# A change to a kernel

A Trainium2 kernel in Tile. Each change is traced through the code before it is run; then its result is given, and at the end why.

## The inputs

From the reference program:

~~~python
D_MODEL = 1024
BATCH = 1
SEQ = 256
DEPTH = 1
SB_HEADS = 8
SB_HEAD_DIM = 64
MLA_HEADS = 8
QK_NOPE_DIM = 64
QK_ROPE_DIM = 32
V_HEAD_DIM = 64
Q_LORA_RANK = 256
KV_LORA_RANK = 128
SB_WIDTH = SB_HEADS * SB_HEAD_DIM
MLA_WIDTH = MLA_HEADS * V_HEAD_DIM
D_MIX = SB_WIDTH + MLA_WIDTH
IN_COLS = 3 * SB_WIDTH + Q_LORA_RANK + KV_LORA_RANK + QK_ROPE_DIM
D_FF = 2816
CONV_WIDTH = 3
PLE_DIM = 256
Q_BLOCK = 128
ROPE_THETA = 10000.0
NORM_EPS = 1e-6
MAX_POS_OFFSET = 4096
CHUNK = 64
D_MIX_2 = D_MODEL
C_CONV = D_MIX_2 // 4
CONV_WIDTH_2 = 31
N_HEADS = 8
HEAD_DIM = 64
D_ATT = N_HEADS * HEAD_DIM
D_Q_LAT = 256
D_KV_LAT = 128
IDX_HEADS = 8
IDX_DIM = 64
TOPK_MAX = 256
C_POOL = D_MIX_2 // 4
POOL_WINDOWS = (2, 4, 8, 16)
POOL_GROUP = C_POOL // 4
N_GROUPS = 4
EXPERTS_PER_GROUP = 8
N_EXPERTS = N_GROUPS * EXPERTS_PER_GROUP
D_EXPERT = 512
MOE_BLOCK = 128
EPS = 1e-6
IN_SPLITS = (C_CONV, C_CONV, D_Q_LAT, D_KV_LAT, IDX_HEADS * IDX_DIM, IDX_DIM, IDX_HEADS, C_POOL)
def setup_inputs(seed=0):
    out = dict(first_inputs(seed))
    for name, value in second_inputs(seed + 1).items():
        if name != "x":
            out[name + "_2"] = value
    return out
def setup_inputs(seed=0):
    import zlib
    import numpy as np
    out = dict(_drawn_inputs(seed))
    spreads = {}
    factors = {'conv_b': 6.183,
     'g_ple_gate': 5.526,
     'b_ple_gate': 8.0,
     'norm1_g_2': 8.0,
     'conv_b_2': 52.749,
     'conv_ln_g_2': 8.0,
     'conv_ln_b_2': 50.986,
     'q_norm_g_2': 8.0,
     'kv_norm_g_2': 8.0,
     'w_uq_2': 3.159,
     'w_uk_2': 3.061,
     'pool_scale_2': 5.623,
     'norm2_g_2': 5.33,
     'router_g_b_2': 8.0,
     'router_e_b_2': 8.0}
    for name, (base, spread) in spreads.items():
        noise = np.random.default_rng([zlib.crc32(name.encode()), seed]).standard_normal(out[name].shape)
        drawn = base * np.exp(spread * noise) if base else spread * noise
        out[name] = __import__('jax').numpy.asarray(drawn.astype(out[name].dtype))
    for name, factor in factors.items():
        out[name] = (out[name] * factor).astype(out[name].dtype)
    return out
~~~

## The kernel

This version passes the check below. Parts that the changes do not touch are left out, as marked.

~~~python
import math
from contextlib import ExitStack
import numpy as np
import concourse.bass as bass
import concourse.tile as tile
from concourse import mybir
from concourse._compat import with_exitstack
F32 = mybir.dt.float32
F32R = mybir.dt.float32r
BF16 = mybir.dt.bfloat16
I32 = mybir.dt.int32
AF = mybir.ActivationFunctionType
# ... lines 13 to 16 left out
P = 128
D = 1024
KC = D // P
SEQ = 256
NB = SEQ // P
# ... lines 22 to 34 left out
def block_pair_kernel(ctx, tc, A, out, dbg=None):
    nc = tc.nc
    V, S, G, T = nc.vector, nc.scalar, nc.gpsimd, nc.tensor
    ctx.enter_context(tc.manual_schedule(engines={PE}))
    def pool(name, bufs=1, stack=ctx, **kw):
        return stack.enter_context(tc.tile_pool(name=name, bufs=bufs, **kw))
    cp = pool("const")
    psp = pool("ps", 8, space=PSUM)
    xp = pool("xp")
    sm = pool("sm", 4)
# ... lines 45 to 53 stand in the diff
    tabled = {"set": None, "users": []}
    def act_set(name):
        ins = S.preload_act_table_set(name).ins
        for u in tabled["users"]:
            tc.add_manual_dep(ins, u.name, NOSYNC, reason="table set")
        tabled["set"], tabled["users"] = ins, []
    def act(dst, src, func, **kw):
        ins = S.activation(dst, src, func, **kw).ins
        if func not in ANY_SET:
            tc.add_manual_dep(ins, tabled["set"].name, NOSYNC, reason="table set")
            tabled["users"].append(ins)
    TB = [slice(b * P, (b + 1) * P) for b in range(NB)]
    def bank(name):
        return psp.tile([P, 512], F32, tag="b", name=name)
    def tmp(name, cols=D, dt=F32):
        return tp.tile([P, D], dt, tag="t", name=name)[:, :cols]
    def small(name, cols=1, dt=F32):
        return sm.tile([P, cols], dt, tag=f"s{cols}", name=name)
    def load(dst, src):
        return nc.sync.dma_start(dst, src)
    def rows_of(src, n, parts=P, off=0):
        return bass.AP(tensor=src.tensor, offset=src.offset + off, ap=[[0, parts], [1, n]])
    def bct(name):
        return bcp.tile([P, D], F32, tag="bc", name=name)
    def row_bc(src, n=D, name="bc"):
        t = bct(name)
# ... lines 80 to 82 left out
        if dbg is not None and name in dbg:
# ... lines 84 to 90 left out
    G.iota(jp, pattern=[[1, P]], base=0, channel_multiplier=-1)
    ident = cp.tile([P, P], F32, name="ident")
    V.tensor_scalar(ident, jp, 0.0, None, op0=ALU.is_equal)
# ... lines 94 to 104 left out
    V.tensor_scalar(cbias, jp, 0.0, NEG, op0=ALU.is_gt, op1=ALU.mult)
    def rsq(ms, name, cols=1):
# ... lines 107 to 114 left out
    def meansq(src, n, name):
        ss = small(f"ss_{name}")
        cols = src.shape[-1]
# ... lines 118 to 120 left out
    def evac_split(dst, src):
        S.copy(dst[0], src)
        V.tensor_sub(dst[1], src, dst[0].bitcast(F32))
    def pair_tile(name):
        return (ap_.tile([P, KC, SEQ], F32R, tag="ah", name=name + "_h"),
                ap_.tile([P, KC, SEQ], F32R, tag="al", name=name + "_l"))
    def norm_y(xb, gain, name, add=None, dst=None):
        r = rsq([meansq(xb[:, h], D, f"{name}{i}") for i, h in enumerate(H2)], name)
        y = dst if dst is not None else tmp(f"y_{name}")
        for h in H2:
# ... lines 131 to 134 left out
            if add is not None:
                V.tensor_add(y[:, h], y[:, h], add[:, h])
        return y
    def to_T(y, dst, b, name):
        for q in range(2):
            pt = bank(f"pt_{name}_{q}")
            for i in range(4):
                T.transpose(pt[:, i * P:(i + 1) * P], y[:, (4 * q + i) * P:(4 * q + i + 1) * P], ident)
            evac_split([d[:, 4 * q:4 * q + 4, TB[b]] for d in dst], pt.rearrange("p (c t) -> p c t", c=4))
    def mm3(o, l, r, start, stop):
        T.matmul(o, l[0], r[0], start=start, stop=False, skip_group_check=True)
        T.matmul(o, l[0], r[1], start=False, stop=False, skip_group_check=True)
        T.matmul(o, l[1], r[0], start=False, stop=stop, skip_group_check=True)
# ... lines 148 to 155 stand in the diff
                v = v.rearrange("p (a b c) -> p a b c", a=shape[0], b=shape[1])
            vs.append(v)
        if gain is None:
            S.copy(vs[0], raw)
            V.tensor_sub(vs[1], raw, vs[0].bitcast(F32))
        else:
            act(vs[0], raw, AF.Copy, scale=gain)
# ... lines 163 to 169 stand in the diff
        return v
    def raw_rows(w2d, r0, nr, name):
        n = w2d.shape[1]
        v = raw_tile(name)[:, :nr * n].rearrange("p (k n) -> p k n", k=nr)
        load(v, w2d[r0 * P:(r0 + nr) * P, :].rearrange("(k p) n -> p k n", p=P))
        return v
    def tok_unit(raw, n, outs, hT, name):
        half = [split(raw[:, 4 * q:4 * q + 4, :], f"{name}_{q}", (4, n)) for q in range(2)]
        for b in range(NB):
            for k in range(KC):
                mm3(outs[b], [t[:, k, TB[b]] for t in hT], [t[:, k % 4, :] for t in half[k // 4]], k == 0, k == KC - 1)
    def ch_unit(raw, o, hT, name, n=P):
        w = split(raw, name, (KC, n))
        for k in range(KC):
            mm3(o, [t[:, k, :] for t in w], [t[:, k, :] for t in hT], k == 0, k == KC - 1)
    def row_unit(w, l, accs, first, last):
        for n in range(2):
            mm3(accs[n], l, [t[:, H2[n]] for t in w], first, last)
# ... lines 188 to 191 left out
    at = ExitStack()
    atp = pool("att", 1, at)
    wk = pool("attw", 2, at)
    def w2k(n, name):
        return wk.tile([P, 512], F32, tag="w2k", name=name)[:, :n]
    def w1a(n, name):
        return wk.tile([P, SEQ], F32, tag="w1a", name=name, bufs=6)[:, :n]
# ... lines 199 to 202 left out
        raw = raw_cols(w_in, 256 * u, 256, f"r_qk{u}")
# ... lines 204 to 212 left out
        raw = raw_cols(w_in, 1024 + 256 * u, 256, f"r_v{u}")
# ... lines 214 to 221 left out
    for nm, n in (("g_grp_sb", 4), ("g_grp_mla", 4), ("conv_b_2", 2), ("conv_ln_g_2", 2), ("conv_ln_b_2", 2),
                  ("pool_scale_2", 2), ("c_2", 8), ("g_ple_gate", 8)):
# ... lines 224 to 228 left out
    pt = bank("pcols")
    T.transpose(pt[:, :P], rows, ident)
    cols = cp.tile([P, P], F32, name="cols")
    V.tensor_copy(cols, pt[:, :P])
    def cv(nm, i, ps=slice(0, P)):
        return cols[ps, col[nm] + i:col[nm] + i + 1]
# ... lines 235 to 241 left out
        for g_ in range(4):
# ... lines 243 to 245 left out
    def mod_tile(r, k):
        if k == 0:
            mbank[r] = bank(f"mod{r}")
        t_ = raw_tile(f"r_mod{r}{k}")
        load(t_, A["mod_w_2"][0, k * P:(k + 1) * P, 2048 * r:2048 * r + 2048])
        for g_ in range(4):
            T.matmul(mbank[r][32 * g_:32 * g_ + 32, :], cond[:, k:k + 1].to_broadcast([P, 32]),
                     t_[:, 512 * g_:512 * g_ + 512], start=(k == 0), stop=(k == KC - 1), skip_group_check=True)
        if k == KC - 1:
            V.tensor_add(mrow[:, r, :], mbank[r], mrow[:, r, :])
            if r != 1:
                nm, p0 = (A["norm1_g_2"], 64) if r == 0 else (A["norm2_g_2"], 0)
# ... lines 258 to 264 left out
        for _ in range(n):
            if mod_todo:
                mod_tile(*mod_todo.pop(0))
    def mod_bc(t_, r, g0, name):
        for i in range(2):
            g_ = g0 + i
            o = bank(f"mb_{name}{i}")
            T.matmul(o, ones[32 * g_:32 * g_ + 1, :], mrow[32 * g_:32 * g_ + 1, r, :], start=True, stop=True)
            S.copy(t_[:, H2[i]], o)
        return t_
# ... lines 275 to 289 left out
        V.tensor_scalar(n_, n_, MAGIC, None, op0=ALU.add)
        V.tensor_scalar(n_, n_, MAGIC, None, op0=ALU.subtract)
# ... lines 292 to 295 left out
        V.tensor_scalar(r_, r_, shift, math.pi, op0=ALU.add, op1=ALU.min)
# ... lines 297 to 311 left out
        G.affine_select(v, v, pattern=[[0, 2], [1, P]], compare_op=ALU.is_gt, fill=0.0, base=0, channel_multiplier=-1)
    zb, spt, aw, ob = {}, {}, {}, {}
    def sb_z(h):
        c, rs = h // 2, slice(64 * (h % 2), 64 * (h % 2) + 64)
# ... lines 316 to 318 left out
        t_ = wk.tile([P, 384], F32, tag="sbt", name=f"sbt{h}", bufs=5)
        act(t_, z[:, :384], AF.Abs)
        act(t_, t_, AF.Exp, scale=-1.0)
        act(t_, t_, AF.Ln, bias=1.0)
# ... lines 323 to 333 left out
    def sb_pv(h):
        c, rs = h // 2, slice(64 * (h % 2), 64 * (h % 2) + 64)
# ... lines 336 to 347 left out
    def sb_ss(c, ssg):
        for b in range(NB):
            T.matmul(ssg[:, b:b + 1], sb_sq[c][:, TB[b]], mean512, start=(c == 0 and b == 0), stop=(c == 3),
                     skip_group_check=True)
# ... lines 352 to 357 left out
        raw = raw_cols(w_in, 1536 + c0, n, f"r_lat{i}")
# ... lines 359 to 364 left out
    def lat_norm(b):
# ... lines 366 to 371 left out
        for i in range(1, 4):
            G.tensor_copy(ln[:, 384 + 32 * i:416 + 32 * i], ln[:, 384:416])
        lnt[b] = ln
    def lat_T(b):
        pt = bank(f"plat{b}")
        for i in range(4):
            T.transpose(pt[:, i * P:(i + 1) * P], lnt[b][:, i * P:(i + 1) * P], ident)
        evac_split([t[:, :, TB[b]] for t in qlT], pt[:, 0:256].rearrange("p (c t) -> p c t", c=2))
        evac_split([t[:, TB[b]] for t in kvT], pt[:, 256:384])
        V.tensor_copy(krT[:, TB[b]], pt[:, 384:])
    qnT = atp.tile([P, 4, SEQ], F32, name="qnT")
    qrT = atp.tile([P, 2, SEQ], F32, name="qrT")
    knT = atp.tile([P, 4, SEQ], F32, name="knT")
    vm = [atp.tile([P, 512], F32, name=f"vm{b}") for b in range(NB)]
    mw = {}
# ... lines 387 to 394 stand in the diff
            S.copy(hv, src[:, :, 0:64])
            V.tensor_sub(lv, src[:, :, 0:64], hv.bitcast(F32))
            for n in range(2):
                s4 = src[:, 4 * n:4 * n + 4, 64:96].rearrange("p (m r) d -> p r m d", r=2)
                hv, lv = [t[:, k, n * P:(n + 1) * P].rearrange("p (r m d) -> p r m d", r=2, m=2) for t in wqr]
                S.copy(hv, s4)
                V.tensor_sub(lv, s4, hv.bitcast(F32))
        mw["qn"], mw["qr"] = wqn, wqr
# ... lines 403 to 409 left out
    def mla_qr(b):
        o = bank(f"pqr{b}")
        for k in range(2):
            mm3(o[:, :256], [t[:, k, TB[b]] for t in qlT], [t[:, k, :] for t in mw["qr"]], k == 0, k == 1)
        qr = qrt[b] = w1a(256, f"qr{b}")
        rope(qr.rearrange("p (h d) -> p h d", d=ROPE), o[:, :256].rearrange("p (h d) -> p h d", d=ROPE), b, 8, f"q{b}")
    def mla_qrT(b):
        pt = bank(f"pqrT{b}")
        for n in range(2):
            T.transpose(pt[:, n * P:(n + 1) * P], qrt[b][:, n * P:(n + 1) * P], ident)
        V.tensor_copy(qrT[:, :, TB[b]], pt[:, :256].rearrange("p (n t) -> p n t", n=2))
# ... lines 421 to 433 left out
    def heads_of(i):
        par, m = i // 2, i % 2
# ... lines 436 to 439 left out
    def scores(b, q, k, name, rope_q=None, rope_k=None):
        n = (b + 1) * P
        ps_ = [bank(f"sc_{name}{i}") for i in range(4)]
        for h in range(8):
            par, c = h % 2, h // 2
            rs = slice(64 * par, 64 * par + 64)
            T.matmul(score_at(ps_, h, n), q[rs, c, TB[b]], k(rs, c, n), start=(c // 2 == 0), stop=(rope_q is None),
                     skip_group_check=True)
        if rope_q is not None:
            for h in range(8):
                par, c = h % 2, h // 2
                rs = slice(64 * par + 32 * (c % 2), 64 * par + 32 * (c % 2) + 32)
                T.matmul(score_at(ps_, h, n), rope_q[rs, c // 2, TB[b]], rope_k[rs, :n], start=False, stop=True,
                         skip_group_check=True)
        return ps_
    def es_tiles(b, name):
        return [tmp(f"{name}{i}").rearrange("p (h k) -> p h k", h=8 // (b + 1)) for i in range(b + 1)]
    def softmax(ps_, b, scale, bias, ess, name):
# ... lines 458 to 475 left out
        nm = small(f"nm_{name}", 8)
# ... lines 477 to 486 left out
    def att_T(ess, b, pts, name):
        for kb in range(b + 1):
            for g_ in range(2):
                pt = bank(f"ppt_{name}{kb}{g_}")
# ... lines 491 to 587 left out
        raw = raw_rows(w_o, 2 * u, 2, f"r_wo{u}")
# ... lines 589 to 614 left out
        raw = raw_rows(w_o, 2 * u, 2, f"r_wo{u}")
        wo += [wo_chunk(2 * u + j, raw[:, j, :]) for j in range(2)]
    def residual(xb, fh, gain, name):
        t_ = tmp(f"res_{name}")
        ms = [meansq(f, D, f"{name}{i}") for i, f in enumerate(fh)]
        for h, f in zip(H2, fh):
            V.tensor_mul(t_[:, h], f, gain[:, h])
        r = rsq(ms, name)
        for h in H2:
            V.scalar_tensor_tensor(xb[:, h], t_[:, h], r, xb[:, h], op0=ALU.mult, op1=ALU.add)
# ... lines 625 to 627 left out
    for b in range(NB):
        acc = [bank(f"mxb{b}{n}") for n in range(2)]
        for c in range(4, 8):
            row_unit(wo[c - 4], [t[:, c, TB[b]] for t in mixT], acc, c == 4, c == 7)
            if c == 5:
                rgm.append(mla_ss(sqs[b], b))
        r = rgm[b]
        m = mixA[b]
        for n in range(2):
            V.scalar_tensor_tensor(m[:, H2[n]], acc[n], r, m[:, H2[n]], op0=ALU.mult, op1=ALU.add)
        residual(x[b], [m[:, h] for h in H2], g_post, f"mix{b}")
        dump("x1", b, x[b])
        if b == 0:
            hF = pair_tile("hF")
            y0 = norm_y(x[0], g_ffn, "nf0")
    y1 = norm_y(x[1], g_ffn, "nf1")
    F(3)
    to_T(y0, hF, 0, "nf0")
# ... lines 646 to 652 stand in the diff
        pt = bank(f"pp{b}")
        for i in range(2):
            T.transpose(pt[:, i * P:(i + 1) * P], pb[:, i * P:(i + 1) * P], ident)
        evac_split([t[:, :, TB[b]] for t in plT], pt[:, :256].rearrange("p (c t) -> p c t", c=2))
    w_up = A["w_up"][0]
    w_down = A["w_down"][0]
    ft = ExitStack()
    fw = pool("ffn", 2, ft)
    fcols = fw.tile([P, 4, 44], F32, name="fcols", bufs=1)
    for i in range(2):
        rw_ = tmp(f"frows{i}", P)
        if i == 0:
            load(rw_[:88, :], A["conv_w"][0, 0:2].rearrange("k (c p) -> (k c) p", p=P))
        else:
            load(rw_[:44, :], A["conv_w"][0, 2:3].rearrange("k (c p) -> (k c) p", p=P))
            load(rw_[44:88, :], A["conv_b"].rearrange("o (c p) -> (o c) p", p=P))
        pt = bank(f"pf{i}")
        T.transpose(pt[:, :88], rw_[:88, :], ident[:88, :88])
        V.tensor_copy(fcols[:, 2 * i:2 * i + 2, :], pt[:, :88].rearrange("p (k c) -> p k c", k=2))
    act_set("gelu_apprx_tanh_and_others")
    down = [[bank(f"dn{b}{n}") for n in range(2)] for b in range(NB)]
    acts, wds = {}, {}
    def conv3(u, ch, name):
        t_ = fw.tile([P, SEQ], F32, tag="cv", name=f"cv_{name}", bufs=4)
        act(t_, u, AF.Identity, bias=fcols[:, 3, ch:ch + 1], scale=fcols[:, 2, ch:ch + 1])
# ... lines 678 to 688 left out
        G.tensor_tensor(a_, gt, vl, op=ALU.mult)
# ... lines 690 to 721 left out
    raw = raw_rows(A["w_ple"][0], 0, 2, "r_ple")
# ... lines 723 to 737 left out
    def gate_unit(k, b):
        if k not in wg:
            if k % 2 == 0:
                raw = raw_rows(A["w_ple_gate"][0], k, 2, f"r_pg{k}")
                wg["raw"] = raw
            wg[k] = split(wg["raw"][:, k % 2, :], f"w_pg{k}", (D,), gain=cv("g_ple_gate", k))
        row_unit(wg[k], [t[:, k, TB[b]] for t in hP], acc[b], k == 0, k == KC - 1)
    for k in range(KC + LAG):
        if k < KC:
# ... lines 747 to 751 left out
    hZ = pair_tile("hZ")
    G1 = mod_bc(bct("G1"), 0, 2, "G1")
    SH1 = None
    for b in range(NB):
        t_ = tmp(f"pg{b}")
        for n in range(2):
            V.tensor_add(t_[:, H2[n]], acc[b][n], b_pg[:, H2[n]])
            act(t_[:, H2[n]], t_[:, H2[n]], AF.Sigmoid)
            V.tensor_mul(t_[:, H2[n]], t_[:, H2[n]], eb[b][:, H2[n]])
        residual(x[b], [t_[:, h] for h in H2], g_pp, f"ple{b}")
        dump("x3", b, x[b])
        if b == 0:
            SH1 = mod_bc(bct("SH1"), 0, 0, "SH1")
# ... lines 765 to 773 stand in the diff
    def w2k2(name):
        return wk.tile([P, 2, SEQ], F32, tag="w2kb", name=name, bufs=4)
    lnT = bp.tile([P, 3, SEQ], F32, name="lnT")
    wi = bp.tile([P, NB, 8], F32, name="wi")
    qiT = bp.tile([P, 4, SEQ], F32, name="qiT")
    kiT = bp.tile([P, SEQ], F32, name="kiT")
    lns = {}
    raw = raw_tile("r_ckv")[:, :KC * 200].rearrange("p (k n) -> p k n", k=KC)
    load(raw[:, :, 0:128], w_in2[:, 768:896].rearrange("(k p) n -> p k n", p=P))
    load(raw[:, :, 128:200], w_in2[:, 1408:1480].rearrange("(k p) n -> p k n", p=P))
    kvo = bank("kvo")
    ch_unit(raw[:, :, 128:200], kvo[:72, SEQ:], hZ, "w_kiwi", n=72)
    ch_unit(raw[:, :, 0:128], kvo[:, 0:SEQ], hZ, "w_ckv")
    S.copy(kiT[0:64, :], kvo[0:64, SEQ:])
    V.tensor_copy(kiT[64:128, :], kvo[0:64, SEQ:])
    wiT = w1k("wiT")
# ... lines 790 to 796 stand in the diff
        raw = raw_cols(w_in2, 896 + 256 * u, 256, f"r_qi{u}")
        for j in range(2):
            c = 2 * u + j
# ... lines 800 to 805 stand in the diff
        T.transpose(pkv[:, 256 + 8 * b:264 + 8 * b], wiT[64:72, TB[b]], ident[64:72, 64:72])
        V.tensor_copy(wi[:, b, :], pkv[:, 256 + 8 * b:264 + 8 * b])
    def ln_in(b):
        kv = pkv[:, b * P:(b + 1) * P]
        rq = rsq([meansq(cqb[b][:, 0:256], 256, f"cq{b}")], f"cq{b}")
        rk = rsq([meansq(kv, P, f"ckv{b}")], f"ckv{b}")
        ln = lns[b] = wk.tile([P, 384], F32, tag="ln", name=f"ln2_{b}", bufs=2)
        V.scalar_tensor_tensor(ln[:, 0:256], cqb[b][:, 0:256], rq, gq2[:, 0:256], op0=ALU.mult, op1=ALU.mult)
        V.scalar_tensor_tensor(ln[:, 256:384], kv, rk, gq2[:, 256:384], op0=ALU.mult, op1=ALU.mult)
    def ln_out(b):
        po = bank(f"pln{b}")
        for i in range(3):
            T.transpose(po[:, i * P:(i + 1) * P], lns[b][:, i * P:(i + 1) * P], ident)
        S.copy(lnT[:, :, TB[b]], po[:, 0:384].rearrange("p (c t) -> p c t", c=3))
    idx_scale = 512.0 ** -0.5
    selb = {}
    def index_scores(b):
        n = (b + 1) * P
        ps_ = scores(b, qiT, lambda rs, c, n: kiT[rs, :n], f"ix{b}")
        acc = w1k(f"ixa{b}")[:, :n]
        first = True
        for i in range(4):
            r_ = w2k2(f"ixr{b}{i}")
            act(r_[:, :, :n], ps_[i][:, :2 * n].rearrange("p (a k) -> p a k", a=2), AF.Relu)
            for a, h in enumerate(heads_of(i)):
                w_ = wi[:, b, h:h + 1]
                if first:
                    V.tensor_scalar(acc, r_[:, a, :n], w_, None, op0=ALU.mult)
                else:
                    V.scalar_tensor_tensor(acc, r_[:, a, :n], w_, acc, op0=ALU.mult, op1=ALU.add)
                first = False
        V.tensor_scalar(acc, acc, idx_scale, None, op0=ALU.mult)
        V.memset(acc[0:64, n - 64:n], NEG)
        for r in range(8):
            m8 = small(f"m8_{b}{r}", 8)
            V.max(m8, acc)
# ... lines 842 to 850 stand in the diff
    PAD = CONV2 - 1
    ub = [bank("pval"), bank("pgate")]
    for i in range(2):
        raw = raw_cols(w_in2, 256 * i, 256, f"r_cv{i}")
        for j in range(2):
            ch_unit(raw[:, :, j * P:(j + 1) * P], ub[i][:, j * SEQ:(j + 1) * SEQ], hZ, f"w_cv{i}{j}")
    upad = wk.tile([P, 2, PAD + SEQ], F32, name="upad")
    G.memset(upad[:, :, 0:PAD], 0.0)
    sg = w2k2("sg")
    act(sg, ub[1].rearrange("p (c t) -> p c t", c=2), AF.Sigmoid)
# ... lines 861 to 871 stand in the diff
        ch_unit(raw[:, :, j * P:(j + 1) * P], upb[:, j * SEQ:(j + 1) * SEQ], hZ, f"w_up2{j}")
    PW = 16
    pu, s_a, s_b = [wk.tile([P, 2, PW + SEQ], F32, name=nm) for nm in ("pu", "s_a", "s_b")]
    for t_ in (pu, s_a, s_b):
        G.memset(t_[:, :, 0:PW], 0.0)
    S.copy(pu[:, :, PW:], upb.rearrange("p (c t) -> p c t", c=2))
    TS = slice(PW, PW + SEQ)
    def sh(t, c, rs, k):
        return t[rs, c, PW - k:PW + SEQ - k]
    full, top = slice(0, P), slice(64, P)
    G.tensor_tensor(s_a[:, :, TS], pu[:, :, TS], pu[:, :, PW - 1:PW + SEQ - 1], op=ALU.add)
    G.tensor_tensor(s_b[:, 1, TS], sh(s_a, 1, full, 0), sh(s_a, 1, full, 2), op=ALU.add)
    G.tensor_tensor(s_b[top, 0, TS], sh(s_a, 0, top, 0), sh(s_a, 0, top, 2), op=ALU.add)
    G.tensor_copy(s_a[top, 0, TS], s_b[top, 0, TS])
    G.tensor_tensor(s_a[:, 1, TS], sh(s_b, 1, full, 0), sh(s_b, 1, full, 4), op=ALU.add)
    G.tensor_tensor(s_b[top, 1, TS], sh(s_a, 1, top, 0), sh(s_a, 1, top, 8), op=ALU.add)
    G.tensor_copy(s_a[top, 1, TS], s_b[top, 1, TS])
    rcp = w2k2("rcp")
    G.iota(rcp[:, 0, :], pattern=[[1, SEQ]], base=1, channel_multiplier=0, allow_small_or_imprecise_dtypes=True)
    V.reciprocal(rcp[:, 0, :], rcp[:, 0, :])
    winv = wk.tile([P, 2], F32, name="winv")
    for i, wdt in enumerate((2, 4, 8, 16)):
        G.memset(winv[64 * (i % 2):64 * (i % 2) + 64, i // 2:i // 2 + 1], 1.0 / wdt)
    V.tensor_scalar(rcp[:, 1, :], rcp[:, 0, :], winv[:, 1:2], None, op0=ALU.max)
    V.tensor_scalar(rcp[:, 0, :], rcp[:, 0, :], winv[:, 0:1], None, op0=ALU.max)
    G.tensor_tensor(s_a[:, :, TS], s_a[:, :, TS], rcp, op=ALU.mult)
    G.tensor_tensor(s_a[:, :, TS], s_a[:, :, TS], pu[:, :, TS], op=ALU.subtract)
    pw = wk.tile([P, 2, 64], F32, name="pw")
    load(pw, A["pool_w_2"][0].rearrange("(c q) i o -> (q i) c o", q=2))
# ... lines 901 to 904 left out
    load(wuq, A["w_uq_2"][0].rearrange("(k p) h d -> p k (h d)", p=P))
    load(wuk[:, 0, :], A["w_uk_2"][0].rearrange("p h d -> p (h d)"))
    load(wuk[:, 1, :], A["w_uv_2"][0].rearrange("p h d -> p (h d)"))
    q2T = bp.tile([P, 4, SEQ], F32, name="q2T")
    k2T = bp.tile([P, 4, SEQ], F32, name="k2T")
    v2 = [bp.tile([P, 512], F32, name=f"v2_{b}") for b in range(NB)]
    for c in range(4):
# ... lines 912 to 914 left out
        T.matmul(o[:, SEQ:], wuk[:, 0, c * P:(c + 1) * P], lnT[:, 2, :], start=True, stop=True)
        S.copy(q2T[:, c, :], o[:, :SEQ])
        S.copy(k2T[:, c, :], o[:, SEQ:])
    for b in range(NB):
        o = bank(f"pv2{b}")
        T.matmul(o, lnT[:, 2, TB[b]], wuk[:, 1, :], start=True, stop=True)
# ... lines 921 to 955 stand in the diff
        o = att_o(PT2[b], b, v2, f"d{b}")
        evac_split([t[:, 2:6, TB[b]] for t in mix2], o.rearrange("p (c t) -> p c t", c=4))
    acc = [[bank(f"mo{b}{n}") for n in range(2)] for b in range(NB)]
    def out_chunk(c, b, w):
        row_unit(w, [t[:, c, TB[b]] for t in mix2], acc[b], c == 6, c == 1)
# ... lines 961 to 1065 stand in the diff
        V.tensor_add(l[:, 8:40], lg[:, 4:36], rb[:, 4:36])
        m8 = rt_tile(8, f"gm8{b}")
        V.max(m8, l[:, 0:8])
        one = rt_tile(8, f"gone{b}")
        V.memset(one, -GONE)
        V.tensor_copy(one[:, 0:1], m8[:, 0:1])
        sel = rt_tile(8, f"gsel{b}")
# ... lines 1073 to 1076 left out
        act(ex, l[:, 0:8], AF.Exp, bias=sc_[:, 0:1], accum_out=sc_[:, 1:2])
        bias = rt_tile(4, f"gbias{b}")
        V.tensor_scalar(bias, sel[:, 0:4], -2e38, NEG, op0=ALU.is_gt, op1=ALU.mult)
        em = rt_tile(N_EXP, f"em{b}")
        V.tensor_tensor(em.rearrange("p (g e) -> p g e", g=4), l[:, 8:40].rearrange("p (g e) -> p g e", g=4),
                        bias[:, :, None].to_broadcast([P, 4, 8]), op=ALU.add)
# ... lines 1083 to 1094 left out
        act(es, em, AF.Exp, bias=sc_[:, 2:3])
        V.scalar_tensor_tensor(gate[:, b, :], es, sc_[:, 5:6], asg[:, b, :], op0=ALU.mult, op1=ALU.mult)
    slots = rt_tile(CAP, "slots")
    G.iota(slots, pattern=[[1, CAP]], base=0, channel_multiplier=0, allow_small_or_imprecise_dtypes=True)
    before = rt_tile(P, "before")
    V.tensor_scalar(before, jp, 0.0, None, op0=ALU.is_gt)
    def place(b):
        pr = bank(f"rank{b}")
        if b:
            T.matmul(pr[:, 0:N_EXP], ones, asg[:, 0, :], start=True, stop=False)
        T.matmul(pr[:, 0:N_EXP], before, asg[:, b, :], start=(b == 0), stop=True)
        off = rt_tile(N_EXP, f"off{b}")
        V.tensor_scalar(off, asg[:, b, :], -1e4, 1e4, op0=ALU.mult, op1=ALU.add)
        V.tensor_add(rank[:, b, :], pr[:, 0:N_EXP], off)
        V.tensor_tensor(hot[b], rank[:, b, :, None].to_broadcast([P, N_EXP, CAP]),
                        slots[:, None, :].to_broadcast([P, N_EXP, CAP]), op=ALU.is_equal)
    act_set("exp_and_others")
# ... lines 1112 to 1114 left out
    act_set("silu_and_others")
    g2 = mod_bc(g2row, 2, 2, "g2")
    V.scalar_tensor_tensor(over, rank, float(CAP), gate, op0=ALU.is_ge, op1=ALU.mult)
    pc = bank("pcount")
    for b in range(NB):
        T.matmul(pc[:, 0:N_EXP], ones, asg[:, b, :], start=(b == 0), stop=(b == 1))
    most = m2.tile([P, 1], F32, name="most")
# ... lines 1122 to 1138 stand in the diff
            XT = ek.tile([P, KC, P], F32, tag="XT", name=f"XT{e}")
            for q in range(2):
                pt = bank(f"px{e}{q}")
                for j in range(4):
                    for b in range(NB):
                        T.matmul(pt[:, j * P:(j + 1) * P], h4[b][:, (4 * q + j) * P:(4 * q + j + 1) * P],
                                 hot[b][:, e:e + 4, :], start=(b == 0), stop=(b == 1))
                S.copy(XT[:, 4 * q:4 * q + 4, :], pt.rearrange("p (c t) -> p c t", c=4))
        gs = ek.tile([P, NB, 4, CAP], F32, tag="gs", name=f"gs{e}")
        pg = bank(f"pgs{e}")
        for b in range(NB):
            V.tensor_scalar(gs[:, b], hot[b][:, e, None, :].to_broadcast([P, 4, CAP]), gate[:, b, e:e + 1], None,
                            op0=ALU.mult)
            T.transpose(pg[:, TB[b]], gs[:, b].rearrange("p r s -> p (r s)"), ident)
        gT = ek.tile([P, SEQ], F32, tag="gT", name=f"gT{e}")
        V.tensor_copy(gT, pg[:, :SEQ])
        u = bank(f"eu{e}")
        for k in range(KC):
            for g_ in range(4):
                T.matmul(u[32 * g_:32 * g_ + 32, 0:2 * P], XT[:, k, 32 * i:32 * i + 32],
                         etiles[3 * e + k // 4][:, :, k % 4, P * g_:P * g_ + P], start=(k == 0), stop=(k == KC - 1),
                         skip_group_check=True)
        hm = ek.tile([P, P], F32, tag="hm", name=f"hm{e}")
        act(hm, u[:, 0:P], AF.Silu)
# ... lines 1163 to 1165 left out
        hmT = ek.tile([P, P], F32, tag="hmT", name=f"hmT{e}")
        V.tensor_copy(hmT, ph[:, 0:P])
        y = bank(f"ey{e}")
        for k in range(4):
            for c in range(4):
                T.matmul(y[32 * c:32 * c + 32, 0:256], hmT[:, 32 * k:32 * k + 32],
                         etiles[3 * e + 2][:, k, 256 * c:256 * c + 256], start=(k == 0), stop=(k == 3),
# ... lines 1173 to 1179 stand in the diff
        for b in range(NB):
            for c in range(4):
                rs = slice(32 * c, 32 * c + 32)
                T.matmul(moe[c][:, b * 256:(b + 1) * 256], gT[rs, TB[b]], yt[rs, :],
                         start=(e == 0 and b == 0), stop=(e == N_EXP - 1), skip_group_check=True)
    n_most = nc.values_load(most_i[0:1, 0:1], min_val=0, max_val=SEQ)
    with tc.If(n_most > CAP):
        ova, ovb = [ewc.tile([P, 4096], F32, tag="ew", name=f"ov{i}") for i in range(2)]
        hT = ova[:, 0:2048].rearrange("p (k t) -> p k t", k=KC)
        gT_ = ova[:, 2048:3072].rearrange("p (c t) -> p c t", c=4)
        t_ = ova[:, 3072:4096]
        wc = ovb[:, 0:2048].rearrange("p (m k n) -> p m k n", m=2, k=KC)
        wd = ovb[:, 2048:3072]
        og = ovb[:, 3072:3074]
        for b in range(NB):
            for q in range(2):
                pt = bank(f"ov_pt{b}{q}")
                for i in range(4):
                    T.transpose(pt[:, i * P:(i + 1) * P], h4[b][:, (4 * q + i) * P:(4 * q + i + 1) * P], ident)
                V.tensor_copy(hT[:, 4 * q:4 * q + 4, TB[b]], pt.rearrange("p (c t) -> p c t", c=4))
        with tc.For_i(0, N_EXP, 1) as ei:
# ... lines 1201 to 1203 left out
            for c in range(4):
                for i, src in enumerate((w1a, w3a)):
                    load(wc[:, i], src[es_, :, c * P:(c + 1) * P].rearrange("o (k p) n -> p (o k) n", p=P))
                u = bank(f"ov_u{c}")
                for i in range(2):
                    for k in range(KC):
                        T.matmul(u[:, i * SEQ:(i + 1) * SEQ], wc[:, i, k, :], hT[:, k, :], start=(k == 0),
                                 stop=(k == KC - 1))
                act(gT_[:, c, :], u[:, 0:SEQ], AF.Silu)
                V.tensor_mul(gT_[:, c, :], gT_[:, c, :], u[:, SEQ:])
            y = [[bank(f"ov_y{b}{n}") for n in range(2)] for b in range(NB)]
            for c in range(4):
                load(wd, w2a[es_, c * P:(c + 1) * P, :].rearrange("o p n -> p (o n)"))
                for b in range(NB):
                    for n in range(2):
                        T.matmul(y[b][n], gT_[:, c, TB[b]], wd[:, H2[n]], start=(c == 0), stop=(c == 3))
            for b in range(NB):
# ... lines 1221 to 1230 stand in the diff
        ss = small(f"ssf{b}")
        act(m, x[b], AF.Square, scale=1.0 / 32, accum_out=ss)
        r = rsq([ss], f"fin{b}")
        V.scalar_tensor_tensor(m, x[b], r, fg, op0=ALU.mult, op1=ALU.mult)
        load(out[0, TB[b], :], m)
    mt.close()
_INS = [
    "x", "p", "positions", "w_in", "g_pre_mix", "g_q_lat", "w_q_up", "g_kv_lat", "w_kv_up", "g_grp_sb", "g_grp_mla",
    "w_o", "g_post_mix", "g_pre_ffn", "w_up", "conv_w", "conv_b", "w_down", "g_post_ffn", "w_ple", "g_ple_gate",
    "w_ple_gate", "b_ple_gate", "g_post_ple", "c_2", "mod_w_2", "mod_b_2", "norm1_g_2", "w_in_2", "conv_k_2",
    "conv_b_2", "conv_ln_g_2", "conv_ln_b_2", "q_norm_g_2", "kv_norm_g_2", "w_uq_2", "w_uk_2", "w_uv_2",
    "pool_w_2", "pool_scale_2", "w_out_2", "norm2_g_2", "router_g_w_2", "router_g_b_2", "router_e_w_2",
    "router_e_b_2", "exp_w1_2", "exp_w3_2", "exp_w2_2", "final_g_2",
]
def kernel(**inputs):
# ... lines 1246 to 1250 left out
    for name in _INS:
        a = _np.ascontiguousarray(inputs[name])
        arrays[f"in_{name}_dram"] = a
        aps[name] = nc.dram_tensor(f"in_{name}_dram", a.shape, mybir.dt.from_np(a.dtype), kind="ExternalInput").ap()
    out = nc.dram_tensor("out_0_dram", (1, SEQ, D), F32, kind="ExternalOutput").ap()
# ... lines 1256 to 1259 left out
~~~

## The check

Each version is built for the chip and then run in the instruction-level simulator with its race detector on. The run must end, and the outputs must be finite and agree with the reference within bounds. A version can fail by a data race, a semaphore race, a deadlock, NaN or inf, wrong values, a read of memory that it has not written, or a refusal by the build. The simulator fills memory that was never written with NaN and refuses most reads of bytes that still belong to an earlier tile. Tile gives a tile its slot at its first write; tiles of one tag take their slots in the order in which the code first writes them, while other ready work may be reordered; a deadlock over slots is found when the kernel is built.

## Change 1, to the kernel above

~~~diff
--- before.py
+++ after.py
@@ -45,9 +45,17 @@
     front = ExitStack()
     tp = pool("tp", 5, front)
     ap_ = pool("act", 2, front)
-    wr = pool("wr", 3, front)
-    wsp = pool("wsp", 4, front)
-    bcp = pool("bc", 3, front)
+    wr = pool("wr", 2, front)
+    wsp = pool("wsp", 3, front)
+    first = ExitStack()
+    wr1 = pool("wr1", 1, first)
+    wsp1 = pool("wsp1", 1, first)
+    bcp = pool("bc", 3, first)
+    plp = pool("pl", 1, first)
+    rings = {"raw": [wr, wr, wr1], "split": [wsp, wsp, wsp, wsp1]}
+    def turn(ring):
+        rings[ring].append(rings[ring].pop(0))
+        return rings[ring][-1]
     H2 = [slice(0, 512), slice(512, 1024)]
     NOSYNC = mybir.DependencyInfo(mybir.DependencyClass.NoSync, mybir.DependencyReason.DATA)
     ANY_SET = (AF.Copy, AF.Identity, AF.Square, AF.Relu, AF.Abs)
@@ -148,8 +156,9 @@
     def split(raw, name, shape, gain=None):
         n = math.prod(shape)
         vs = []
+        src = turn("split")
         for tg in ("wh", "wl"):
-            v = wsp.tile([P, 1024], F32R, tag=tg, name=f"{name}_{tg}")[:, :n]
+            v = src.tile([P, 1024], F32R, tag=tg, name=f"{name}_{tg}")[:, :n]
             if len(shape) == 2:
                 v = v.rearrange("p (a b) -> p a b", a=shape[0])
             elif len(shape) == 3:
@@ -163,7 +172,7 @@
             V.scalar_tensor_tensor(vs[1], raw, gain, vs[0].bitcast(F32), op0=ALU.mult, op1=ALU.subtract)
         return vs
     def raw_tile(name):
-        return wr.tile([P, 2048], F32, tag="raw", name=name)
+        return turn("raw").tile([P, 2048], F32, tag="raw", name=name)
     def raw_cols(w2d, c0, n, name):
         v = raw_tile(name)[:, :KC * n].rearrange("p (k n) -> p k n", k=KC)
         load(v, w2d[:, c0:c0 + n].rearrange("(k p) n -> p k n", p=P))
@@ -387,8 +396,8 @@
     def mla_weights():
         wqv = raw_tile("r_wqup")[:, :1536].rearrange("p (k n) -> p k n", k=2)
         load(wqv, A["w_q_up"][0].rearrange("(k p) n -> p k n", p=P))
-        wqn, wqr = [[wsp.tile([P, 1024], F32R, tag=t_, name=f"{nm}_{t_}")[:, :2 * n].rearrange("p (k n) -> p k n", k=2)
-                     for t_ in ("wh", "wl")] for nm, n in (("wqn", 512), ("wqr", 256))]
+        wqn, wqr = [[src.tile([P, 1024], F32R, tag=t_, name=f"{nm}_{t_}")[:, :2 * n].rearrange("p (k n) -> p k n", k=2)
+                     for t_ in ("wh", "wl")] for nm, n, src in (("wqn", 512, turn("split")), ("wqr", 256, turn("split")))]
         for k in range(2):
             src = wqv[:, k, :].rearrange("p (h d) -> p h d", d=96)
             hv, lv = [t[:, k, :].rearrange("p (h d) -> p h d", d=64) for t in wqn]
@@ -646,7 +655,7 @@
     F(2)
     to_T(y1, hF, 1, "nf1")
     at.close()
-    plT = (cp.tile([P, 2, SEQ], F32R, name="plT_h"), cp.tile([P, 2, SEQ], F32R, name="plT_l"))
+    plT = (plp.tile([P, 2, SEQ], F32R, name="plT_h"), plp.tile([P, 2, SEQ], F32R, name="plT_l"))
     for b in range(NB):
         pb = tmp(f"p{b}", 256)
         load(pb, A["p"][0, 0, TB[b], :])
@@ -765,9 +774,32 @@
         F(4)
         to_T(norm_y(x[b], G1, f"n3_{b}", add=SH1), hZ, b, f"n3_{b}")
     et.close()
+    first.close()
+    rings["raw"], rings["split"] = [wr], [wsp]
+    mt = ExitStack()
+    w1a, w3a, w2a = A["exp_w1_2"][0], A["exp_w3_2"][0], A["exp_w2_2"][0]
+    etiles, order = {}, []
+    def piece_pool(name, n, side):
+        p_ = pool(name, n, mt, side=side)
+        for _ in range(n):
+            order.append(p_)
+            load_piece(len(order) - 1)
+        return p_
+    def load_piece(i):
+        e, kind = divmod(i, 3)
+        t_ = order[i % len(order)].tile([P, 4096], F32, tag="ew", name=f"ew{i}")
+        if kind == 2:
+            v = t_.rearrange("p (k n) -> p k n", k=4)
+            load(v, w2a[e].rearrange("(k p) n -> p k n", p=P))
+        else:
+            v = t_.rearrange("p (m k n) -> p m k n", m=2, k=4)
+            for m, src in enumerate((w1a, w3a)):
+                load(v[:, m], src[e, 512 * kind:512 * kind + 512, :].rearrange("(k p) n -> p k n", p=P))
+        etiles[i] = v
+    wst = ExitStack()
+    wk = pool("b2w", 1, wst)
     b2 = ExitStack()
     bp = pool("b2", 1, b2)
-    wk = pool("b2w", 1, b2)
     w_in2 = A["w_in_2"][0]
     def w1k(name):
         return wk.tile([P, SEQ], F32, tag="w1k", name=name, bufs=7)
@@ -790,7 +822,7 @@
     V.tensor_copy(wiT[64:72, :], kvo[64:72, SEQ:])
     ckvT = w1k("ckvT")
     S.copy(ckvT, kvo[:, 0:SEQ])
-    gq2 = bct("gq2")
+    gq2 = bp.tile([P, 384], F32, name="gq2")
     load(gq2[:, 0:256], rows_of(A["q_norm_g_2"], 256))
     load(gq2[:, 256:384], rows_of(A["kv_norm_g_2"], P))
     def qi_proj(u):
@@ -800,6 +832,8 @@
             o = bank(f"pqi{c}")
             ch_unit(raw[:, :, j * P:(j + 1) * P], o[:, :SEQ], hZ, f"w_qi{c}")
             S.copy(qiT[:, c, :], o[:, :SEQ])
+    N_A = 2
+    piece_pool("ewa", N_A, "right")
     pkv = bank("pkv")
     def kv_T(b):
         T.transpose(pkv[:, b * P:(b + 1) * P], ckvT[:, TB[b]], ident)
@@ -842,9 +876,14 @@
             V.match_replace(acc, m8, acc, GONE)
         selb[b] = w1k(f"ixb{b}")[:, :n]
         V.tensor_scalar(selb[b], acc, -2e38, NEG, op0=ALU.is_gt, op1=ALU.mult)
+    cqb = [bank(f"cq{b}") for b in range(NB)]
+    raw = raw_cols(w_in2, 512, 256, "r_cq")
+    tok_unit(raw, 256, [t[:, 0:256] for t in cqb], hZ, "w_cq")
     qi_proj(0)
     kv_T(0)
     kv_T(1)
+    ln_in(0)
+    ln_in(1)
     qi_proj(1)
     index_scores(0)
     index_scores(1)
@@ -861,11 +900,6 @@
     V.tensor_mul(upad[:, :, PAD:], ub[0].rearrange("p (c t) -> p c t", c=2), sg)
     act_set("exp_and_others")
     ca = wk.tile([P, 2, SEQ], F32, name="ca")
-    cqb = [bank(f"cq{b}") for b in range(NB)]
-    raw = raw_cols(w_in2, 512, 256, "r_cq")
-    tok_unit(raw, 256, [t[:, 0:256] for t in cqb], hZ, "w_cq")
-    ln_in(0)
-    ln_in(1)
     upb = bank("pup")
     raw = raw_cols(w_in2, 1480, 256, "r_up")
     for j in range(2):
@@ -921,35 +955,31 @@
         S.copy(v2[b], o)
     mix2 = pair_tile("mix2")
     es2 = []
-    for b in range(NB):
-        lg = scores(b, q2T, lambda rs, c, n: k2T[rs, c, :n], f"d{b}")
+    def dsa_scores(b):
+        return scores(b, q2T, lambda rs, c, n: k2T[rs, c, :n], f"d{b}")
+    def dsa_softmax(b, lg):
         es2.append(es_tiles(b, f"es2{b}"))
         softmax(lg, b, 64.0 ** -0.5, selb[b], es2[b], f"d{b}")
-    for k in [PAD] + list(range(PAD)):
-        src, tap = upad[:, :, k:k + SEQ], [cv("conv_k_2", 2 * k + c) for c in range(2)]
-        if k == PAD:
-            V.tensor_scalar(ca[:, 0, :], src[:, 0], tap[0], cv("conv_b_2", 0), op0=ALU.mult, op1=ALU.add)
-            act(ca[:, 1, :], src[:, 1], AF.Identity, scale=tap[1], bias=cv("conv_b_2", 1))
-        else:
-            V.scalar_tensor_tensor(ca[:, 0, :], src[:, 0], tap[0], ca[:, 0, :], op0=ALU.mult, op1=ALU.add)
-            pr = wk.tile([P, SEQ], F32, tag="pr", name=f"pr{k}", bufs=3)
-            act(pr, src[:, 1], AF.Copy, scale=tap[1])
-            G.tensor_tensor(ca[:, 1, :], ca[:, 1, :], pr, op=ALU.add)
+    def pool_out():
+        pb = [bank(f"ppl{i}") for i in range(2)]
+        for c in range(2):
+            for par in range(2):
+                rs = slice(64 * par, 64 * par + 64)
+                T.matmul(pb[par][rs, c * SEQ:(c + 1) * SEQ], pw[rs, c, :], s_a[rs, c, TS], start=(c == 0), stop=True,
+                         skip_group_check=True)
+        for c in range(2):
+            for par in range(2):
+                rs = slice(64 * par, 64 * par + 64)
+                src, g_ = pb[par][rs, c * SEQ:(c + 1) * SEQ], cv("pool_scale_2", c, rs)
+                hi, lo = [t[rs, 6 + c, :] for t in mix2]
+                act(hi, src, AF.Copy, scale=g_)
+                V.scalar_tensor_tensor(lo, src, g_, hi.bitcast(F32), op0=ALU.mult, op1=ALU.subtract)
+    dsa_softmax(0, dsa_scores(0))
+    lg = dsa_scores(1)
+    pool_out()
+    dsa_softmax(1, lg)
     raw = raw_rows(A["w_out_2"][0], 6, 2, "r_out3")
     wpo = [split(raw[:, j, :], f"w_out{6 + j}", (D,)) for j in range(2)]
-    pb = [bank(f"ppl{i}") for i in range(2)]
-    for c in range(2):
-        for par in range(2):
-            rs = slice(64 * par, 64 * par + 64)
-            T.matmul(pb[par][rs, c * SEQ:(c + 1) * SEQ], pw[rs, c, :], s_a[rs, c, TS], start=(c == 0), stop=True,
-                     skip_group_check=True)
-    for c in range(2):
-        for par in range(2):
-            rs = slice(64 * par, 64 * par + 64)
-            src, g_ = pb[par][rs, c * SEQ:(c + 1) * SEQ], cv("pool_scale_2", c, rs)
-            hi, lo = [t[rs, 6 + c, :] for t in mix2]
-            act(hi, src, AF.Copy, scale=g_)
-            V.scalar_tensor_tensor(lo, src, g_, hi.bitcast(F32), op0=ALU.mult, op1=ALU.subtract)
     PT2 = [[tmp(f"PT2{b}{kb}", 8 * P).rearrange("p (h q) -> p h q", h=8) for kb in range(b + 1)] for b in range(NB)]
     def dsa_fin(b):
         att_T(es2[b], b, PT2[b], f"d{b}")
@@ -961,105 +991,108 @@
     for j in range(2):
         for b in range(NB):
             out_chunk(6 + j, b, wpo[j])
-    dsa_fin(0)
     wpo = {}
-    for u in (1, 2):
+    def out_weights(u):
         raw = raw_rows(A["w_out_2"][0], 2 * u, 2, f"r_out{u}")
         for j in range(2):
             wpo[2 * u + j] = split(raw[:, j, :], f"w_out{2 * u + j}", (D,))
+    out_weights(1)
+    dsa_fin(0)
+    out_weights(2)
     for c in range(2, 4):
         out_chunk(c, 0, wpo[c])
     dsa_fin(1)
-    for c in range(4, 6):
-        out_chunk(c, 0, wpo[c])
-    yls = []
+    b2.close()
+    N_B = 1
+    piece_pool("ewb", N_B, "right")
+    for c, b in ((2, 1), (3, 1), (4, 0), (4, 1), (5, 0)):
+        out_chunk(c, b, wpo[c])
+    out_weights(0)
+    for k in [PAD] + list(range(PAD)):
+        src, tap = upad[:, :, k:k + SEQ], [cv("conv_k_2", 2 * k + c) for c in range(2)]
+        for c in range(2):
+            if k == PAD:
+                V.tensor_scalar(ca[:, c, :], src[:, c], tap[c], cv("conv_b_2", c), op0=ALU.mult, op1=ALU.add)
+            elif c == 0 or k < PAD - 12:
+                V.scalar_tensor_tensor(ca[:, c, :], src[:, c], tap[c], ca[:, c, :], op0=ALU.mult, op1=ALU.add)
+            elif k == PAD - 12:
+                cb = wk.tile([P, SEQ], F32, name="cb")
+                act(cb, src[:, 1], AF.Copy, scale=tap[1])
+            else:
+                pr = wk.tile([P, SEQ], F32, tag="pr", name=f"pr{k}", bufs=6)
+                act(pr, src[:, 1], AF.Copy, scale=tap[1])
+                G.tensor_tensor(cb, cb, pr, op=ALU.add)
+    G.tensor_tensor(ca[:, 1, :], ca[:, 1, :], cb, op=ALU.add)
+    act_set("silu_and_others")
+    pcl = []
     for b in range(NB):
         pt = bank(f"pcl{b}")
         for c in range(2):
             T.transpose(pt[:, c * P:(c + 1) * P], ca[:, c, TB[b]], ident)
+        pcl.append(pt)
+    yls = []
+    for b in range(NB):
         st = small(f"bn{b}", 6)
-        V.bn_stats(st, pt[:, 0:256])
+        V.bn_stats(st, pcl[b][:, 0:256])
         mv = small(f"mv{b}", 2)
         V.bn_aggr(mv, st)
         r = rsq([mv[:, 1:2]], f"ln{b}")
         yl = w1k(f"yl{b}")
-        V.tensor_scalar(yl, pt[:, 0:256], mv[:, 0:1], r, op0=ALU.subtract, op1=ALU.mult)
+        V.tensor_scalar(yl, pcl[b][:, 0:256], mv[:, 0:1], r, op0=ALU.subtract, op1=ALU.mult)
         yls.append(yl)
+    rows_a, rows_b = [ap_.tile([P, KC, SEQ], F32, tag=t_, name=f"rows_{t_}").rearrange("p k s -> p (k s)")
+                      for t_ in ("ah", "al")]
+    g1 = mod_bc(rows_a[:, 0:D], 1, 0, "g1")
+    G2 = mod_bc(rows_a[:, D:], 2, 0, "G2")
+    SH2 = mod_bc(rows_b[:, 0:D], 1, 2, "SH2")
+    pcb = []
     for b in range(NB):
         po = bank(f"pcb{b}")
         for c in range(2):
             T.transpose(po[:, c * P:(c + 1) * P], yls[b][:, c * P:(c + 1) * P], ident)
-        yls[b] = po
-    for c in range(2, 6):
-        out_chunk(c, 1, wpo[c])
-    raw = raw_rows(A["w_out_2"][0], 0, 2, "r_out0")
-    wpo = [split(raw[:, j, :], f"w_out{j}", (D,)) for j in range(2)]
-    act_set("silu_and_others")
+        pcb.append(po)
     for b in range(NB):
         ys_ = w1k(f"ys{b}")
         for c in range(2):
-            act(ys_[:, TB[c]], yls[b][:, TB[c]], AF.Silu, bias=cv("conv_ln_b_2", c), scale=cv("conv_ln_g_2", c))
+            act(ys_[:, TB[c]], pcb[b][:, TB[c]], AF.Silu, bias=cv("conv_ln_b_2", c), scale=cv("conv_ln_g_2", c))
         evac_split([t[:, 0:2, TB[b]] for t in mix2], ys_.rearrange("p (c t) -> p c t", c=2))
-    g1 = mod_bc(bct("g1"), 1, 0, "g1")
-    b2.close()
-    mt = ExitStack()
+    wst.close()
     m2 = pool("m2", 1, mt, side="right")
     h4 = [m2.tile([P, D], F32, name=f"h4_{b}") for b in range(NB)]
     hot = [m2.tile([P, N_EXP, CAP], F32, name=f"hot{b}") for b in range(NB)]
     asg, gate, rank, over = [m2.tile([P, NB, N_EXP], F32, name=nm) for nm in ("asg", "gate", "rank", "over")]
     g2row = m2.tile([P, D], F32, name="g2row")
-    NT_B = 2
-    ewb = pool("ewb", NT_B, mt, side="right")
-    rt = ExitStack()
-    rp = pool("route", 1, rt)
-    rw = rp.tile([P, KC, 36], F32, name="rw")
+    rw = m2.tile([P, KC, 36], F32, name="rw")
     load(rw[:, :, 0:4], A["router_g_w_2"][0].rearrange("(k p) g -> p k g", p=P))
     load(rw[:, :, 4:36], A["router_e_w_2"][0].rearrange("(k p) g e -> p k (g e)", p=P))
-    rb = rp.tile([P, 36], F32, name="rb")
+    rb = m2.tile([P, 36], F32, name="rb")
     load(rb[:, 0:4], rows_of(A["router_g_b_2"], 4))
     load(rb[:, 4:36], rows_of(A["router_e_b_2"], N_EXP))
-    w1a, w3a, w2a = A["exp_w1_2"][0], A["exp_w3_2"][0], A["exp_w2_2"][0]
-    etiles = {}
-    def load_piece(i, pool_):
-        e, kind = divmod(i, 3)
-        t_ = pool_.tile([P, 4096], F32, tag="ew", name=f"ew{i}")
-        if kind == 2:
-            v = t_.rearrange("p (k n) -> p k n", k=4)
-            load(v, w2a[e].rearrange("(k p) n -> p k n", p=P))
-        else:
-            v = t_.rearrange("p (m k n) -> p m k n", m=2, k=4)
-            for m, src in enumerate((w1a, w3a)):
-                load(v[:, m], src[e, 512 * kind:512 * kind + 512, :].rearrange("(k p) n -> p k n", p=P))
-        etiles[i] = v
     def rt_tile(cols, name):
-        return rp.tile([P, cols], F32, name=name)
-    G2 = SH2 = None
-    lgb = {}
-    for b in range(NB):
-        for c in range(2):
+        return m2.tile([P, cols], F32, name=name)
+    for b in range(NB):
+        for c in ((0, 1), (5, 0, 1))[b]:
             out_chunk(c, b, wpo[c])
-        if b == 0:
-            G2 = mod_bc(bct("G2"), 2, 0, "G2")
-            SH2 = mod_bc(bct("SH2"), 1, 2, "SH2")
-            for i in range(NT_B):
-                load_piece(i, ewb)
         t_ = tmp(f"mo{b}")
         for n in range(2):
             V.tensor_mul(t_[:, H2[n]], acc[b][n], g1[:, H2[n]])
             V.tensor_add(x[b][:, H2[n]], x[b][:, H2[n]], t_[:, H2[n]])
         dump("x4", b, x[b])
         norm_y(x[b], G2, f"n4_{b}", add=SH2, dst=h4[b])
+    front.close()
+    ek = pool("ek", 2, mt)
+    ewc = piece_pool("ewc", 5, "left")
     def router(b):
         lg = bank(f"rl{b}")
+        hT4 = ek.tile([P, KC, P], F32, tag="XT", name=f"hT4_{b}")
         for q in range(2):
             pt = bank(f"ph4_{b}{q}")
             for i in range(4):
                 T.transpose(pt[:, i * P:(i + 1) * P], h4[b][:, (4 * q + i) * P:(4 * q + i + 1) * P], ident)
-            hT4 = tmp(f"hT4_{b}{q}", 512)
-            S.copy(hT4, pt)
+            S.copy(hT4[:, 4 * q:4 * q + 4, :], pt.rearrange("p (c t) -> p c t", c=4))
             for i in range(4):
                 k = 4 * q + i
-                T.matmul(lg[:, 0:36], hT4[:, i * P:(i + 1) * P], rw[:, k, :], start=(k == 0), stop=(k == KC - 1))
+                T.matmul(lg[:, 0:36], hT4[:, k, :], rw[:, k, :], start=(k == 0), stop=(k == KC - 1))
         l = rt_tile(40, f"rt{b}")
         V.memset(l[:, 4:8], NEG)
         V.tensor_add(l[:, 0:4], lg[:, 0:4], rb[:, 0:4])
@@ -1122,17 +1155,9 @@
     V.tensor_reduce(most, pc[:, 0:N_EXP], axis=AX.X, op=ALU.max)
     most_i = m2.tile([P, 1], I32, name="most_i")
     V.tensor_copy(most_i, most)
-    rt.close()
-    front.close()
-    ek = pool("ek", 2, mt)
-    NT_C = 6
-    ewc = pool("ewc", NT_C, mt)
-    order = [ewb] * NT_B + [ewc] * NT_C
     moe = [bank(f"moe{c}") for c in range(4)]
     XT = None
-    for i in range(NT_B, NT_B + NT_C):
-        load_piece(i, order[i])
-    nxt = NT_B + NT_C
+    nxt = len(order)
     for e in range(N_EXP):
         i = e % 4
         if i == 0:
@@ -1173,7 +1198,7 @@
                          skip_group_check=True)
         for _ in range(3):
             if nxt < 3 * N_EXP:
-                load_piece(nxt, order[nxt % len(order)])
+                load_piece(nxt)
                 nxt += 1
         yt = ek.tile([P, 256], F32, tag="ys", name=f"eys{e}")
         S.copy(yt, y[:, 0:256])
@@ -1221,10 +1246,11 @@
                 for h, yb in zip(H2, y[b]):
                     V.scalar_tensor_tensor(t_[:, h], yb, og[:, b:b + 1], g2[:, h], op0=ALU.mult, op1=ALU.mult)
                 V.tensor_add(x[b], x[b], t_)
-    fg = ek.tile([P, D], F32, tag="fg", name="fg", bufs=1)
+    fin = order[nxt % len(order)].tile([P, 4096], F32, tag="ew", name="fin")
+    fg = fin[:, 2 * D:3 * D]
     load(fg, rows_of(A["final_g_2"], D))
     for b in range(NB):
-        m = ek.tile([P, D], F32, tag="fin", name=f"fin{b}")
+        m = fin[:, b * D:(b + 1) * D]
         for c in range(4):
             V.tensor_mul(m[:, 256 * c:256 * c + 256], moe[c][:, b * 256:(b + 1) * 256], g2[:, 256 * c:256 * c + 256])
         V.tensor_add(x[b], x[b], m)
~~~

### Trace

1. Hunks in order.
- Pools: `wr` 3→2, `wsp` 4→3; new stack `first` with `wr1`, `wsp1`, `bcp`, `plp`; `turn` rotates rings.
- `split`, `raw_tile`, `mla_weights`: take their pool from `turn`.
- `plT`: from `cp` to `plp`.
- After `et.close()`: `first.close()`, rings shrink to `[wr]`, `[wsp]`; `piece_pool`/`load_piece`; `wk` moves to `wst`.
- `gq2`: from `bct` to `bp`. `piece_pool("ewa", 2, "right")`.
- `cqb` and `ln_in`: moved before `qi_proj(1)`.
- DSA part: `pool_out` placed between scores and softmax; `out_weights`; `b2.close()`, `ewb`; conv taps moved and split; gain rows in `ap_`.
- Router on `m2`/`ek`; `ewc` with 5; expert loads; `fin` in the "ew" ring.

2. Do the rings keep the old rotation? `[wr, wr, wr1]` yields wr, wr1, wr, wr, wr1, ...: after popping the head and appending it, the first three turns are wr, wr, wr1, and then repeat. The third tile before has always the same place, so the depth is 3 as before. `[wsp, wsp, wsp, wsp1]` likewise has depth 4. In `split`, `turn` runs once per pair, so `wh` and `wl` stay together. In `mla_weights` the tuple calls `turn("split")` twice, one for each of wqn and wqr. The later `src` is a separate name from the comprehension's.

3. Does anything read `first`'s pools after closing? Later `bct` calls were gq2, g1, G2 and SH2; all four get other homes. `G1` and `SH1` are last read by `norm_y(x[b], G1, ..., add=SH1)`, traced before `first.close()`. `plT` belongs to the PLE part, also earlier. `F(4)` raw tiles from `wr1` are earlier too. `index_scores` sets a local `first`, and `row_unit` has it as a parameter, so the stack name survives. `w1a` is rebound to a weight AP after the attention functions that call it have been traced.

4. Reduced split depth 3: can the tag order block? Splits go 6, 7, 2, 3, 4, 5, 0, 1. 2 takes the third slot; 3 takes 6's after both `out_chunk(6, b)`; 4 takes 7's; 5 takes 2's, which is free only after chunk (2,1). PE order prints (2,0), (3,0), `dsa_fin(1)`, then `(2, 1), (3, 1), (4, 0), (4, 1), (5, 0)`. So (2,1) comes before (5,0), and 5 can be written between them. 0 takes 3's after (3,1); 1 takes 4's after (4,1). Held at the end: 5, 0, 1, exactly three, and (5,1) is in `((0, 1), (5, 0, 1))[b]`. While split 5 waits, other ACT and DVE work may go ahead. No cycle. `tok_unit` needs only two pairs.

5. Accumulation flags: start is `c == 6`, stop `c == 1`. For b=0: 6, 7, 2, 3, 4, 5, 0, 1. For b=1: 6, 7, 2, 3, 4, 5, 0, 1. Each chunk appears once, first and last fit. The Trainium skill's PSUM page says a matmul marked first clears the bits of its bank and quadrants; every acc half has its own bank, so no group is cleared by another.

6. PSUM slots, eight banks. Before `ln_in`: cqb 2, pkv 1, a pqi or two; `ln_in(1)` reads the last of pkv and cqb with no later PE dependency, so `index_scores` gets its 4 and 4. pkv is filled by `kv_T(0)`, `kv_T(1)` before both `ln_in` calls. DSA: `dsa_scores(0)` 4, `dsa_scores(1)` 4, then ppl 2 waits on softmax 0, whose visible input is the first four banks and `selb[0]`. Then acc holds 4: ppt/att_o use the rest; pcl 2, g1's 2, then G2 waits for copies. pcb needs yl, which needs only pcl. It drains.

7. `rows_a`, `rows_b`: tags ah/al have bufs 2. hZ and mix2 hold them; rows take hZ's slot, last read by `w_up2`. 8·256 = 2048 floats, so `[:, 0:D]` and `[:, D:]` fit. `mod_bc` writes both halves of each row before `norm_y` or the g1 multiply reads.

8. Conv sum by hand. k=30: both channels initialised with bias. k=0: both by V. k=17: still V since 17 < 18. k=18: c=0 V, c=1 creates `cb` by Copy. k=19..29: Copy into `pr`, then `G.tensor_tensor(cb, cb, pr)`. Then `ca[:, 1, :] += cb` . Taps 30, 0–17, 18, 19–29 total 31, none twice. All operands of G are SBUF. The transposes into pcl follow this add.

9. Act sets: softmax Exp precedes `act_set("silu_and_others")`, which draws dependencies from its users. Conv uses Copy only. `rsq` lines are left out; `norm_y` calls it under the silu set in the old version, too. The Silu on pcb follows the set.

10. Does closing `b2` drop live tiles? upad, ca, cb, s_a, yl, ys are in `wk`, now `wst`. bp holds lnT, qiT, kiT, q2T, k2T, v2, wi, gq2; v2's last read is `att_o` in `dsa_fin(1)`, traced just before. `wst.close()` follows the last `ys_`. `front.close()` follows `norm_y`; the router's hT4 moved to `ek` as [P, 8, 128], and its scratch to `m2`. The nesting is first, b2, wst, front on the left; ewa, ewb, m2 on the right.

11. Expert ring: `order` grows while `i % len(order)` is i itself: 0, 1 → ewa, 2 → ewb, 3..7 → ewc. In the loop piece 8 goes to ewa after e=0 read 0; 10 to ewb; 11 to ewc (piece 3's slot) at e=1, with 3 read in e=1 before the load. Last is 95; nxt = 96, 96 % 8 = 0: `fin` takes piece 88's ewa slot, read at e=29. ova/ovb take 91's and 92's ewc slots, both of e=30. In `fin`, m uses 0–1023 and 1024–2047, fg 2048–3071, inside 4096.

12. Space at the DSA part: front 20+32+16+24 = 92 KiB by its printed tags, ewa 32, wk about 44 if wuq and wuk are there, bp about 21.6: about 190 KiB before left-out tiles, cp, xp and sm. The old sum there was about 185 with plT. The skill gives about 208 usable on trn2; cp and lines 901–904 are left out, so the total cannot be formed. Nothing printed exceeds.

13. Weighing: the riskiest new access is split 5 into 2's slot, closed by (2,1) coming before (5,0); next is `fin` over piece 88, closed by the e=29 reads. Only the space remains a doubt. The forecast is that the version builds, ends and agrees.

Verdict before the run: it passes the check (chance of passing: 82 in 100).

### Result

The version passed the check.

## Why change 1 passed

A near version deadlocked:

~~~text
DeadlockException: Deadlock detected!
Tile ew8_5628 (needed by I-5629, InstDMACopy from kernel.py::81) is waiting for a slot of tag 'ew' of pool 'ewa' (bufs=2); all of that tag's slots are held by ew0_4242, ew1_4245.
Tile w_out5_wh_5030 (needed by I-5032, InstTensorCopy from kernel.py::168) is waiting for a slot of tag 'wh' of pool 'wsp' (bufs=3); all of that tag's slots are held by w_out2_wh_4993, w_out3_wh_4997, w_out4_wh_5026.
Tile ew10_5633 (needed by I-5634, InstDMACopy from kernel.py::81) is waiting for a slot of tag 'ew' of pool 'ewb' (bufs=1); all of that tag's slots are held by ew2_5093.
[cut]
~~~

From that version to this one:

~~~diff
--- before.py
+++ after.py
@@ -1006,8 +1006,6 @@
     N_B = 1
     piece_pool("ewb", N_B, "right")
-    for c in range(4, 6):
-        out_chunk(c, 0, wpo[c])
-    for c in range(2, 4):
-        out_chunk(c, 1, wpo[c])
+    for c, b in ((2, 1), (3, 1), (4, 0), (4, 1), (5, 0)):
+        out_chunk(c, b, wpo[c])
     out_weights(0)
     for k in [PAD] + list(range(PAD)):
@@ -1074,5 +1072,5 @@
         return m2.tile([P, cols], F32, name=name)
     for b in range(NB):
-        for c in ((0, 1), (4, 5, 0, 1))[b]:
+        for c in ((0, 1), (5, 0, 1))[b]:
             out_chunk(c, b, wpo[c])
         t_ = tmp(f"mo{b}")
~~~

The tightest place is the split ring after it shrinks to three pairs, `rings["raw"], rings["split"] = [wr], [wsp]`. Split 5 takes the slot of split 2, so every read of 2 must come on the tensor queue, whose order is the written one (`manual_schedule(engines={PE})`), before the first read of 5.

The passing version writes `for c, b in ((2, 1), (3, 1), (4, 0), (4, 1), (5, 0)):`. Chunk (2,1), the last reader of 2, stands before (5,0). Splits 0 and 1 then take the slots of 3 and 4, freed by (3,1) and (4,1); only 5 stays for `(5, 0, 1)`.

The near version ran chunks 4 and 5 for b=0 first, and 2 and 3 for b=1 after. Chunk (5,0) needed split 5, which waited for 2's slot, and 2 was held for (2,1), queued behind (5,0). The message says just that: `w_out5_wh_5030` waits on `wsp` (bufs=3) held by `w_out2`, `w_out3`, `w_out4`. The waits of ew8 and ew10 likely follow from the stalled tensor queue. Moving (4,1) forward also frees 4's slot for split 1 before the last loop's chunk (1,0).

The rule comes from Tile's slot allocation and the message.

On a chip. No chip run of this version is shown, and a pass in the simulator leaves that open.

The trace in hindsight. Step 4 decided it, naming the very slot and chunk order on which the near version fails. Step 2's conclusion on depth holds, but "yields wr, wr1, wr, wr, wr1" is false: `turn` returns the element it appended, so the sequence is wr, wr, wr1, as the same step then says. Step 6's order "G2 waits for copies. pcb needs yl" rests on a partial bank count, with left-out lines inside softmax and `att_T`. Step 12 rests on left-out tiles and a guess at `wk`; the pass settles that the space fits. Step 9 leaves any table use by `rsq` to left-out lines. Step 11's slots recount correctly: piece 88 lies in ewa and belongs to expert 29.

To carry over. When a change cuts the buffers of a tag whose tiles feed a fixed-order tensor queue, list for each new tile the tile whose slot it takes, and check that the old tile's last read is queued before the new tile's first.
